# A change to a kernel

A Trainium2 kernel in Tile. Each change is traced through the code before it is run; then its result is given, and at the end why.

## The inputs

From the reference program:

~~~python
D_MODEL = 1024
BATCH = 1
SEQ = 1024
DEPTH = 1
DEC_BATCH = 1
DEC_SEQ = 32
PAST_LEN = 512
CHUNK = 64
N_META = 16
Q_BLOCK = 128
SB_HEADS = 8
SB_HEAD_DIM = 64
SB_WIDTH = SB_HEADS * SB_HEAD_DIM
HG_HEADS = 4
HG_HEAD_DIM = 128
HG_WIDTH = HG_HEADS * HG_HEAD_DIM
D_FF = 2816
EPS = 1e-6
IN_SPLITS = [SB_WIDTH, SB_WIDTH, SB_WIDTH, HG_WIDTH, HG_WIDTH, HG_WIDTH, HG_WIDTH, D_MODEL, D_MODEL]
N_IN = sum(IN_SPLITS)
kernel_name = 'streaming_stickbreak_hgrn2_macaron'
_drawn_inputs = setup_inputs
def setup_inputs(seed: int = 0) -> dict:
    key = jax.random.key(seed)
    ks = jax.random.split(key, 32)
    nrm = lambda k, s, sc: jax.random.normal(k, s, jnp.float32) * sc
    gain = lambda k, s: 1.0 + 0.02 * jax.random.normal(k, s, jnp.float32)
    L_cache = N_META + PAST_LEN
    return {
        'x_prompt': nrm(ks[0], (BATCH, SEQ, D_MODEL), 1.0),
        'x_sample': nrm(ks[1], (DEC_BATCH, DEC_SEQ, D_MODEL), 1.0),
        'cache_sb_k': nrm(ks[2], (DEPTH, DEC_BATCH, L_cache, SB_HEADS, SB_HEAD_DIM), 1.0),
        'cache_sb_v': nrm(ks[3], (DEPTH, DEC_BATCH, L_cache, SB_HEADS, SB_HEAD_DIM), 1.0),
        'state_hgrn': nrm(ks[4], (DEPTH, DEC_BATCH, HG_HEADS, HG_HEAD_DIM, HG_HEAD_DIM), 0.5),
        'meta_tokens': nrm(ks[5], (N_META, D_MODEL), 1.0),
        'ffn1_norm': gain(ks[6], (DEPTH, D_MODEL)),
        'ffn1_w_gate': nrm(ks[7], (DEPTH, D_MODEL, D_FF), D_MODEL ** -0.5),
        'ffn1_w_up': nrm(ks[8], (DEPTH, D_MODEL, D_FF), D_MODEL ** -0.5),
        'ffn1_w_down': nrm(ks[9], (DEPTH, D_FF, D_MODEL), D_FF ** -0.5),
        'mix_norm': gain(ks[10], (DEPTH, D_MODEL)),
        'w_in': nrm(ks[11], (DEPTH, D_MODEL, N_IN), D_MODEL ** -0.5),
        'b_gate': nrm(ks[12], (DEPTH, 2 * D_MODEL), 0.02),
        'hg_lb_logits': nrm(ks[13], (DEPTH + 1, HG_WIDTH), 0.1),
        'hg_out_norm': gain(ks[14], (DEPTH, HG_WIDTH)),
        'w_branch_a': nrm(ks[15], (DEPTH, SB_WIDTH, D_MODEL), SB_WIDTH ** -0.5),
        'w_branch_b': nrm(ks[16], (DEPTH, HG_WIDTH, D_MODEL), HG_WIDTH ** -0.5),
        'w_out': nrm(ks[17], (DEPTH, D_MODEL, D_MODEL), D_MODEL ** -0.5),
        'ffn2_norm': gain(ks[18], (DEPTH, D_MODEL)),
        'ffn2_w_gate': nrm(ks[19], (DEPTH, D_MODEL, D_FF), D_MODEL ** -0.5),
        'ffn2_w_up': nrm(ks[20], (DEPTH, D_MODEL, D_FF), D_MODEL ** -0.5),
        'ffn2_w_down': nrm(ks[21], (DEPTH, D_FF, D_MODEL), D_FF ** -0.5),
        'final_norm': gain(ks[22], (D_MODEL,)),
    }
def setup_inputs(seed=0):
    import zlib
    import numpy as np
    out = dict(_drawn_inputs(seed))
    spreads = {}
    factors = {'ffn1_norm': 5.47,
     'b_gate': 22.554,
     'hg_out_norm': 64.0,
     'ffn2_norm': 8.0,
     'final_norm': 7.965,
     'cache_sb_k': 8.0,
     'cache_sb_v': 6.738}
    for name, (base, spread) in spreads.items():
        noise = np.random.default_rng([zlib.crc32(name.encode()), seed]).standard_normal(out[name].shape)
        drawn = base * np.exp(spread * noise) if base else spread * noise
        out[name] = __import__('jax').numpy.asarray(drawn.astype(out[name].dtype))
    for name, factor in factors.items():
        out[name] = (out[name] * factor).astype(out[name].dtype)
    return out
~~~

## The kernel

This version passes the check below. Parts that the changes do not touch are left out, as marked.

~~~python
from contextlib import ExitStack
import numpy as np
import concourse.bass as bass
import concourse.tile as tile
from concourse import mybir
from concourse._compat import with_exitstack
F32 = mybir.dt.float32
F32R = mybir.dt.float32r
BF16 = mybir.dt.bfloat16
AF = mybir.ActivationFunctionType
ALU = mybir.AluOpType
AX = mybir.AxisListType
P = 128
D = 1024
KC = D // P
N_META = 16
SEQ = 1024
NS = 32
T = N_META + SEQ + NS
SAMP0 = N_META + SEQ
TT = ((0, 400), (400, 384), (784, 288))
TD = ((16, 384), (400, 384), (784, 288))
# ... lines 23 to 26 left out
HD = 64
HG = 4
L_CACHE = 528
EPS = 1e-6
NEG = -1.0e30
COL_QA, COL_KA, COL_VA, COL_ZF, COL_IH, COL_QH, COL_G, COL_GA, COL_GB = (
    0, 512, 1024, 1536, 2048, 2560, 3072, 3584, 4608)
BL = 32
GW = 384
LEVELS = (64, 32, 16, 8, 4, 2, 1)
NF = len(LEVELS) - 1
def _constants():
    ident = np.eye(P, dtype=np.float32)
# ... lines 40 to 42 left out
    sample = np.tile(causal[:NS, :NS], (4, 1))
    s = np.arange(BL)
    masks = []
    for L in LEVELS[2:]:
        same = (s[:, None] // (2 * L)) == (s[None, :] // (2 * L))
        left = (s[:, None] // L) % 2 == 0
        right = (s[None, :] // L) % 2 == 1
        masks.append((same & left & right).astype(np.float32))
    masks.append(np.eye(BL, dtype=np.float32))
    masks = np.tile(np.stack(masks, 1).reshape(BL, NF * BL), (4, 1))
    return np.ascontiguousarray(
        np.concatenate([ident, ones, causal, sample, masks], 1))
C_ID, C_ON, C_CA, C_SM, C_HG, C_END = 0, 128, 256, 384, 416, 416 + NF * BL
BANKS = {"mm": 2, "z": 4, "tr": 1, "o": 1}
def rev(ap):
    last = ap.ap[-1]
    return bass.AP(ap.tensor, ap.offset + (last[1] - 1) * last[0],
                   [list(x) for x in ap.ap[:-1]] + [[-last[0], last[1]]])
@with_exitstack
def tile_encoder_step(ctx, tc, x_prompt, x_sample, cache_k, cache_v, state_hgrn, meta_tokens,
                      ffn1_norm, ffn1_w_gate, ffn1_w_up, ffn1_w_down, mix_norm, w_in, b_gate,
                      hg_lb_logits, hg_out_norm, w_branch_a, w_branch_b, w_out,
# ... lines 65 to 71 stand in the diff
        load = A.preload_act_table_set(name).ins
        for i in table["used"]:
            tc.add_manual_dep(load, i.name, order, reason="table")
        table["set"], table["used"], table["name"] = load, [], name
    def act(out, in_, func, **more):
        i = A.activation(out, in_, func, **more).ins
        tc.add_manual_dep(i, table["set"].name, order, reason="table")
        table["used"].append(i)
    base = ctx.enter_context(tc.tile_pool(name="base", bufs=1))
    wp = ctx.enter_context(tc.tile_pool(name="wp", bufs=3))
    psum = ctx.enter_context(tc.tile_pool(name="psum", bufs=2, space=bass.MemoryType.PSUM))
    dram = ctx.enter_context(tc.tile_pool(name="dram", bufs=1, space=bass.MemoryType.DRAM))
    rot = [0]
    def bank(tag=None, rotate=False):
        if rotate:
            tag = ("mm", "z", "mm", "z", "tr", "z", "o", "z")[rot[0] % 8]
            rot[0] += 1
        return psum.tile([P, 512], F32, tag=tag, name=f"ps_{tag}", bufs=BANKS[tag])
    cst = base.tile([P, C_CA], F32, name="cst")
    nc.sync.dma_start(cst, const[:, :C_CA])
    cst2 = base.tile([P, C_END - C_CA], F32, name="cst2")
    ident = cst[:, C_ID:C_ID + P]
    causal = cst2[:, :P]
    smask = cst2[:, C_SM - C_CA:C_SM - C_CA + NS]
# ... lines 96 to 99 left out
    identb = base.tile([P, P], BF16, name="identb")
    causalb = base.tile([P, P], BF16, name="causalb")
    epsb = base.tile([P, 1], F32, name="epsb")
    V.memset(epsb, EPS)
    oneb = base.tile([P, 1], F32, name="oneb")
    V.memset(oneb, 1.0)
    functions("natural_log_exp_and_others")
    class Wide:
        def __init__(self, tag, dt):
            self.tiles = [base.tile([P, KC, n], dt, tag=f"{tag}{j}", name=f"{tag}{j}")
                          for j, (_, n) in enumerate(TT)]
# ... lines 111 to 117 left out
    def weights(parts, own=None):
        raw = wp.tile([P, D], F32, tag="raw", name="raw", bufs=2)
        n = 0
        for src, k in parts:
            m = src.shape[-1]
            dst = raw[:, n:n + k * m]
            if k > 1:
                nc.sync.dma_start(dst.rearrange("p (k m) -> p k m", k=k),
                                  src.rearrange("(k p) m -> p k m", p=P))
            else:
                nc.sync.dma_start(dst, src)
            n += k * m
        if own is None:
            hi = wp.tile([P, D], F32R, tag="whi", name="whi")
            lo = wp.tile([P, D], F32R, tag="wlo", name="wlo")
        else:
            hi, lo = own()
        A.activation(hi, raw, AF.Copy)
        V.tensor_tensor(lo, raw, hi.bitcast(F32), op=ALU.subtract)
        return hi, lo
    mark = [None]
    def products(ps, n, terms):
        last = len(terms) - 1
        for j, (wh, wl, xh, xl) in enumerate(terms):
            PE.matmul(ps[:, :n], wh, xh, start=(j == 0), stop=False)
            PE.matmul(ps[:, :n], wh, xl, start=False, stop=False)
            mark[0] = PE.matmul(ps[:, :n], wl, xh, start=False, stop=(j == last)).ins
    def ktile(w, k):
        return w[:, k * P:(k + 1) * P]
    def split(dst_h, dst_l, src):
        A.activation(dst_h, src, AF.Copy)
        V.tensor_tensor(dst_l, src, dst_h.bitcast(F32), op=ALU.subtract)
    width = [TW]
    def normalise(pool, srcs, xh, xl, j, R, t0, n):
# ... lines 152 to 158 left out
        for first, last, eng in ((0, 5, G), (5, KC, V)):
# ... lines 160 to 171 left out
        waiting.append(finish)
    waiting = []
    def finish_one():
        while waiting:
            waiting.pop(0)()
# ... lines 177 to 182 left out
        act(y, y, AF.Exp, scale=-0.5)
        G.tensor_tensor(ms, ms, y, op=ALU.mult)
        G.tensor_tensor(ms, ms, y, op=ALU.mult)
# ... lines 186 to 193 left out
    def ffn(pool, tiles, acc, xh, xl, R, w_gate, w_up, w_down, own, final, after, opening, later=None):
# ... lines 195 to 204 left out
            def gate(t0, n, tag=None):
                return dot(gh, gl, t0, n, tag)
# ... lines 207 to 250 left out
    xh, xl = big("xh", F32R), big("xl", F32R)
    R = base.tile([P, T], F32, tag="R", name="R")
    x1_dram = dram.tile([P, KC, T], F32, name="x1_dram")
    gate_dram = dram.tile([16, P, T], F32, name="gate_dram")
    with tc.tile_pool(name="f1", bufs=2) as pool:
        parts = [(meta_tokens, 0, N_META)]
# ... lines 257 to 261 left out
        def load(t0, n):
            loaded[t0] = []
            for src, c, r in parts:
                if t0 <= c < t0 + n:
                    tag = slots.pop(0)
                    xt = pool.tile([P, D], F32, tag=tag, name="xt", bufs=depth[tag])
                    nc.sync.dma_start(xt[:r], src)
                    loaded[t0].append((xt, c - t0, r))
# ... lines 270 to 325 left out
        def spread(r1, t0, n):
            ps = bank("z")
            diag = pool.tile([P, width[0]], F32, tag="tot", name="tot", bufs=2)
# ... lines 329 to 332 left out
        def own():
            hi = pool.tile([P, D], F32R, tag="dh", name="dh", bufs=2)
            lo = pool.tile([P, D], F32R, tag="dl", name="dl", bufs=2)
# ... lines 336 to 338 left out
        R1 = base.tile([P, T], F32, tag="R", name="R")
# ... lines 340 to 356 left out
        oab = big("acc", F32)
        xh, xl, R = xh1, xl1, R1
        def project(col, evac, tiles=TT):
            project_all([(col, evac)], tiles)
        def project_all(units, tiles=TT, rotate=False, between=None):
            ws = [weights([(w_in[0][:, col:col + P], KC)]) for col, _ in units]
            pending = []
            for t0, n in tiles:
                for (wh, wl), (_, evac) in zip(ws, units):
                    ps = bank("mm", rotate=rotate)
                    products(ps, n, [(ktile(wh, k), ktile(wl, k), xh[:, k, t0:t0 + n], xl[:, k, t0:t0 + n])
                                     for k in range(KC)])
                    if pending:
                        pending.pop()()
                    later = evac(ps, t0, n)
                    if later:
                        pending.append(later)
                if between:
                    between()
            if pending:
                pending.pop()()
        def zf_unit(h):
            def evac(ps, t0, n):
                z = oab[:, h, t0:t0 + n]
                V.tensor_tensor(z, ps[:, :n], R[:, t0:t0 + n], op=ALU.mult)
                act(z, z, AF.Sigmoid)
            return COL_ZF + h * P, evac
        project_all([zf_unit(h) for h in range(3)], TT, True, finish_one)
    def gate_units(pool, js):
        project_all([gate_spec(pool, j) for j in js], TD)
    def gate_unit(pool, j):
        gate_units(pool, [j])
    def gate_spec(pool, j):
        def evac(ps, t0, n):
            st = pool.tile([P, GW], F32, tag="gst", name="gst", bufs=2)
            V.tensor_tensor(st[:, :n], ps[:, :n], R[:, t0:t0 + n], op=ALU.mult)
# ... lines 393 to 400 stand in the diff
                st = pool.tile([P, GW], F32, tag="gst", name="gst", bufs=2)
                sg = oab[:, 4 + h, t0:t0 + n]
                V.tensor_tensor(sg, ps[:, :n], R[:, t0:t0 + n], op=ALU.mult)
                act(st[:, :n], sg, AF.Sigmoid)
                V.scalar_tensor_tensor(sg, sg, hgn[:, h:h + 1], st[:, :n], op0=ALU.mult, op1=ALU.mult)
            return COL_G + h * P, evac
        project_all([zf_unit(3)], TT, True)
        for h in range(HG):
            project_all([g_unit(h)], TD, True)
        functions("natural_log_exp_and_others")
        lmax = base.tile([P, HG], F32, name="lmax")
        V.tensor_tensor(lmax, lg[:, 0, :], lg[:, 1, :], op=ALU.max)
        for l in range(2):
            V.tensor_tensor(lg[:, l, :], lg[:, l, :], lmax, op=ALU.subtract)
        act(lg, lg, AF.Exp)
        lsum = base.tile([P, HG], F32, name="lsum")
        V.tensor_tensor(lsum, lg[:, 0, :], lg[:, 1, :], op=ALU.add)
        V.reciprocal(lsum, lsum)
        for l in range(2):
            V.tensor_tensor(lg[:, l, :], lg[:, l, :], lsum, op=ALU.mult)
        lb = base.tile([P, HG], F32, name="lb")
        V.tensor_tensor(lb, lg[:, 0, :], lg[:, 1, :], op=ALU.add)
        V.tensor_tensor(lb, lb, lg[:, 0, :], op=ALU.subtract)
        omlb = base.tile([P, HG], F32, name="omlb")
        V.tensor_scalar(omlb, lb, -1.0, 1.0, op0=ALU.mult, op1=ALU.add)
# ... lines 426 to 429 left out
        def head_units(h):
            qs, ivs, ims = heads.setdefault(h, ([], [], []))
# ... lines 432 to 436 left out
            def evac_i(ps, t0, n):
                ih = pool.tile([P, TW], F32, tag="ih", name="ih", bufs=2)
                V.tensor_tensor(ih[:, :n], ps[:, :n], R[:, t0:t0 + n], op=ALU.mult)
                def rows():
                    pt = bank("tr")
                    iv = pool.tile([P, GW], F32, tag="iv", name="iv", bufs=4)
                    r0, npr = (N_META if t0 == 0 else 0), (n // P)
# ... lines 444 to 456 left out
        def decays(f, kg, q, r0, wr, wf):
# ... lines 458 to 460 left out
            def pairs(a, o=0):
# ... lines 462 to 499 left out
            def halves(a, o=0):
                return a[:, o:o + wf].rearrange("p (n h l) -> p n h l", h=2, l=L)
# ... lines 502 to 523 left out
        for h in range(HG):
            qs, ivs, ims = heads.pop(h)
            S = None
            for g, (t0, n) in enumerate(TT):
# ... lines 528 to 542 left out
                kt = pool.tile([P, 4 * P], F32, tag="kt", name="kt", bufs=2)
# ... lines 544 to 551 left out
                def scores(pp, c, blocks):
                    for l in range(NF):
                        for i in range(blocks):
                            x = c + i * BL
                            fine = l < NF - 1
                            left = ms[l + 2][:, x:x + BL] if fine else kg[:, r0 + x:r0 + x + BL]
                            right = ms[l + 2][:, x:x + BL] if fine else q[:, x:x + BL]
                            PE.matmul(pp[i * BL:(i + 1) * BL, (l + 3) * BL:(l + 4) * BL], left, right,
                                      start=True, stop=True)
                    rows = blocks * BL
                    pm = pool.tile([P, NF * BL], F32, tag="pm", name="pm", bufs=2)
                    V.tensor_tensor(pm[:rows], pp[:rows, 3 * BL:(NF + 3) * BL], hmask[:rows], op=ALU.mult)
                    sd = pool.tile([P, BL], F32, tag="sd", name="sd", bufs=2)
                    V.tensor_reduce(sd[:rows], pm[:rows].rearrange("p (l t) -> p t l", l=NF), axis=AX.X, op=ALU.add)
                    return sd
                def chunk(j):
# ... lines 568 to 579 left out
                    for i in range(4):
                        rows = slice(i * BL, (i + 1) * BL)
                        (G if i < 2 else V).tensor_copy(sc[rows, rows], sd[rows])
                    return sc
                ready = [chunk(0), chunk(1)]
# ... lines 585 to 595 left out
                po = bank("o" if g % 2 == 0 else "z")
# ... lines 597 to 607 left out
                if g == 2:
# ... lines 609 to 614 left out
                    PE.matmul(po[:, c:c + NS], Sin, qe[:, c:c + NS], start=False, stop=True)
                    new = state()
                    V.scalar_tensor_tensor(new, Sin, total[1], pU[:, 3 * P:], op0=ALU.mult, op1=ALU.add)
                    nc.sync.dma_start(o_shg[0, 0, h], new)
                    nc.sync.dma_start(o_phg[0, 0, h], S)
                if fill[3 * h + g] == 2:
                    gate_unit(pool, units.pop(0))
                sq = pool.tile([P, GW], F32, tag="gst", name="sq", bufs=2)
                A.activation(sq[:, :wr], po[:, :wr], AF.Square)
                pn = bank("z")
                PE.matmul(pn[:, :wr], ones, sq[:, :wr], start=True, stop=True)
                xs = pool.tile([P, GW], F32, tag="xs", name="xs")
                y = pool.tile([P, GW], F32, tag="y", name="y")
                V.tensor_scalar(xs[:, :wr], pn[:, :wr], 1.0 / P, EPS, op0=ALU.mult, op1=ALU.add)
                act(y[:, :wr], xs[:, :wr], AF.Ln)
                act(y[:, :wr], y[:, :wr], AF.Exp, scale=-0.5)
                G.tensor_tensor(xs[:, :wr], xs[:, :wr], y[:, :wr], op=ALU.mult)
                G.tensor_tensor(xs[:, :wr], xs[:, :wr], y[:, :wr], op=ALU.mult)
                V.tensor_scalar(xs[:, :wr], xs[:, :wr], -0.5, 1.5, op0=ALU.mult, op1=ALU.add)
                G.tensor_tensor(y[:, :wr], y[:, :wr], xs[:, :wr], op=ALU.mult)
                V.tensor_tensor(y[:, :wr], y[:, :wr], po[:, :wr], op=ALU.mult)
                ob = oab[:, 4 + h, t0 + r0:t0 + n]
                G.tensor_tensor(ob, ob, y[:, :wr], op=ALU.mult)
                if fill[3 * h + g]:
# ... lines 639 to 840 stand in the diff
                        for j in range(4):
# ... lines 842 to 849 stand in the diff
            split(oh[:, k, t0:t0 + n], ol[:, k, t0:t0 + n], oab[:, k, t0:t0 + n])
    width[0] = GW
    with tc.tile_pool(name="f2", bufs=2) as pool:
        acc = big("acc", F32)
        for t0, n in TD:
            nc.sync.dma_start(acc[:, :, t0:t0 + n], x1_dram[:, :, t0:t0 + n])
        def merge(m):
            wh, wl = weights([(w_branch_a[0][:, m * P:(m + 1) * P], 4), (w_branch_b[0][:, m * P:(m + 1) * P], 4)])
            mh = pool.tile([P, T], F32R, tag="mh", name="mh", bufs=4)
            ml = pool.tile([P, T], F32R, tag="ml", name="ml", bufs=4)
            ga = pool.tile([P, T], F32, tag="ga", name="ga")
            gb = pool.tile([P, T], F32, tag="gb", name="gb")
            for j, g in ((m, ga), (8 + m, gb)):
                nc.sync.dma_start(g[:, N_META:], gate_dram[j, :, N_META:])
                act(g[:, N_META:], g[:, N_META:], AF.Sigmoid, bias=bg[:, j:j + 1])
            for t0, n in TD:
                s = slice(t0, t0 + n)
                for k0, g in ((0, ga), (4, gb)):
                    ps = bank(rotate=True)
                    products(ps, n, [(ktile(wh, k), ktile(wl, k), oh[:, k, s], ol[:, k, s])
                                     for k in range(k0, k0 + 4)])
                    V.tensor_tensor(g[:, s], ps[:, :n], g[:, s], op=ALU.mult)
                G.tensor_tensor(ga[:, s], ga[:, s], gb[:, s], op=ALU.add)
                split(mh[:, s], ml[:, s], ga[:, s])
            return mh, ml
        xh2, xl2 = big("xh", F32R), big("xl", F32R)
        R2 = base.tile([P, T], F32, tag="R", name="R")
# ... lines 877 to 884 left out
        def out_block(cs, mids, last):
            ws = [weights([(w_out[0][c * P:(c + 1) * P, :], 1)]) for c in cs]
            def one(m, t0, n):
# ... lines 888 to 910 left out
        ready = [0]
        def after2(t0, n):
            while ready[0] < 9:
# ... lines 914 to 928 left out
                rs = pool.tile([P, 1], F32, tag="rs", name="rs")
# ... lines 930 to 940 left out
        def opening(gate, up, finish):
# ... lines 942 to 944 left out
            with tc.issue_after(mark[0]):
                waiting.pop(0)()
# ... lines 947 to 964 left out
    arrays, args = {}, []
# ... lines 966 to 975 left out
~~~

## The check

Each version is built for the chip and then run in the instruction-level simulator with its race detector on. The run must end, and the outputs must be finite and agree with the reference within bounds. A version can fail by a data race, a semaphore race, a deadlock, NaN or inf, wrong values, a read of memory that it has not written, or a refusal by the build. The simulator fills memory that was never written with NaN and refuses most reads of bytes that still belong to an earlier tile. Tile gives a tile its slot at its first write; tiles of one tag take their slots in the order in which the code first writes them, while other ready work may be reordered; a deadlock over slots is found when the kernel is built.

## Change 1, to the kernel above

~~~diff
--- before.py
+++ after.py
@@ -65,7 +65,20 @@
                       ffn2_norm, ffn2_w_gate, ffn2_w_up, ffn2_w_down, final_norm, const,
                       y_prompt, y_sample, o_pk, o_pv, o_phg, o_sk, o_sv, o_shg):
     nc = tc.nc
-    V, A, G, PE = nc.vector, nc.scalar, nc.gpsimd, nc.tensor
+    V, A, G = nc.vector, nc.scalar, nc.gpsimd
+    class InOrder:
+        on, last = False, None
+        def queue(self, made):
+            if self.on:
+                if self.last is not None:
+                    tc.add_manual_dep(made.ins, self.last.name, order, reason="order")
+                self.last = made.ins
+            return made
+        def matmul(self, *args, **more):
+            return self.queue(nc.tensor.matmul(*args, **more))
+        def transpose(self, *args, **more):
+            return self.queue(nc.tensor.transpose(*args, **more))
+    PE = InOrder()
     table = {"set": None, "used": []}
     order = mybir.DependencyInfo(mybir.DependencyClass.NoSync, mybir.DependencyReason.DATA)
     def functions(name):
@@ -393,8 +406,7 @@
             nc.sync.dma_start(gate_dram[j, :, t0:t0 + n], st[:, :n])
         return COL_GA + j * P, evac
     units = list(range(16))
-    fill = (1, 1, 1, 1, 1, 1, 1, 1, 1, 1, 1, 0)
-    between = (0, 0, 1, 2)
+    fill = (1, 0, 1, 1, 0, 1, 1, 0, 1, 1, 1, 0)
     with tc.tile_pool(name="hg", bufs=1) as pool:
         def g_unit(h):
             def evac(ps, t0, n):
@@ -639,202 +651,204 @@
                     gate_unit(pool, units.pop(0))
     V.tensor_copy(identb, ident)
     V.tensor_copy(causalb, causal)
+    functions("sigmoid_and_others")
     with tc.tile_pool(name="at", bufs=1) as pool:
-        pairs, samp = {}, {}
-        def raw(p, col, c, tiles=TT):
-            f = pool.tile([P, T], F32, tag="raw", name="raw", bufs=3)
-            def evac(ps, t0, n):
-                V.scalar_tensor_tensor(f[:, t0:t0 + n], ps[:, :n], c, R[:, t0:t0 + n],
-                                       op0=ALU.mult, op1=ALU.mult)
-            project_all([(col + p * P, evac)], tiles, p == 0)
-            return f
+        ends = pool.tile([P, 2 * NS], F32, name="ends")
+        G.memset(ends, 0.0)
         def keep(f):
             t = pool.tile([P, NS], F32, tag="keep", name="keep", bufs=8)
             A.activation(t, f[:, SAMP0:SAMP0 + NS], AF.Copy)
             return t
-        def pair_q(p):
-            f = raw(p, COL_QA, HD ** -0.5, TD)
-            pairs[p] = [f]
-            samp[p] = [keep(f)]
-        def pair_k(p):
-            f = raw(p, COL_KA, 1.0)
-            pairs[p].append(f)
-            samp[p].append(keep(f))
-        def pair_v(p):
-            f = raw(p, COL_VA, 1.0)
-            vt = pool.tile([P, 9, P], F32, tag="vt", name="vt", bufs=2)
-            vs = pool.tile([NS, P], F32, tag="vs", name="vs", bufs=4)
-            rows_out(p, pairs[p][1], o_pk, o_sk, None, None)
-            rows_out(p, f, o_pv, o_sv, vt, vs)
-            pairs[p].append(vt)
-            samp[p].append(vs)
-        def halves(f, spans, name):
-            hi = pool.tile([P, SAMP0], F32R, tag=name + "h", name=name + "h")
-            lo = pool.tile([P, SAMP0], F32R, tag=name + "l", name=name + "l")
-            return [(hi, lo, f, a, b) for a, b in spans]
-        def rows_out(p, src, dp, ds, vt, vs):
-            hs = slice(2 * p, 2 * p + 2)
-            for g in range(2):
-                ps = bank("tr" if p else "z")
-                for j in range(4):
-                    c = N_META + g * 512 + j * P
-                    PE.transpose(ps[:, j * P:(j + 1) * P], src[:, c:c + P], ident)
-                if vt is not None:
-                    dst = vt[:, 4 * g:4 * g + 4, :]
+        def fine(p):
+            out = []
+            for name in "qk":
+                out.append([pool.tile([P, SEQ], F32R, tag=name + x, name=name + x) for x in "hl"])
+            for a, b in ((0, 400), (400, 784), (784, SEQ)):
+                for name, (hi, lo) in zip("qk", out):
+                    f = raws[p][name]
+                    split(hi[:, a:b], lo[:, a:b], f[:, a:b])
+            return out
+        def weigh(parts, n, carry):
+            rows = parts[-1][0].stop
+            left = pool.tile([P, 513], F32, tag="left", name="left", bufs=4)
+            at = pool.tile([P, 512], F32, tag="aa", name="aa", bufs=4)
+            st = left[:, 512 - n:512]
+            for r, z in parts:
+                act(st[r], z, AF.Sigmoid, scale=-1.0)
+                act(at[r, :n], z, AF.Sigmoid)
+            if carry is None:
+                G.memset(left[:rows, 512:], 1.0)
+            else:
+                G.tensor_copy(left[:rows, 512:], carry[:rows])
+            one = oneb[:rows, 0:1].to_broadcast([rows, n])
+            V.tensor_tensor_scan(rev(st[:rows]), rev(st[:rows]), one,
+                                 1.0 if carry is None else carry[:rows], op0=ALU.mult, op1=ALU.mult)
+            V.tensor_tensor(at[:rows, :n], at[:rows, :n], left[:rows, 513 - n:], op=ALU.mult)
+            return at, left[:, 512 - n:513 - n]
+        def flip(at, rows, cols, tag="tr"):
+            ps = bank(tag)
+            for j, (c, w) in enumerate(cols):
+                PE.transpose(ps[:w, j * rows:(j + 1) * rows], at[:rows, c:c + w], ident[:rows, :rows])
+            out = pool.tile([P, 512], F32, tag="aT", name="aT", bufs=2)
+            for w in sorted({w for _, w in cols}):
+                of = [j for j, c in enumerate(cols) if c[1] == w]
+                x, y = of[0] * rows, (of[-1] + 1) * rows
+                if w == P:
+                    A.activation(out[:, x:y], ps[:, x:y], AF.Copy)
                 else:
-                    dst = pool.tile([P, 4, P], F32, tag="kt", name="kt", bufs=1)
-                A.activation(dst, ps.rearrange("p (j c) -> p j c", c=P), AF.Copy)
-                r0 = N_META + g * 512
+                    V.tensor_copy(out[:w, x:y], ps[:w, x:y])
+            return out
+        raws, values_of, hilo, samp = {}, {}, {}, {}
+        class Whole:
+            def __init__(self, p, i, k0, k1, carry, group):
+                self.p, self.i, self.k0, self.k1, self.carry, self.group = p, i, k0, k1, carry, group
+                self.n = k1 - k0
+                self.diag = k1 == P * (i + 1)
+                self.cols = [(c, P) for c in range(0, self.n, P)]
+            def scores(self):
+                p, w = self.p, self.n
+                if p not in hilo:
+                    hilo[p] = fine(p)
+                (qh, ql), (kh, kl) = hilo[p]
+                zps = [bank("z"), bank("z")]
+                qc, kc = slice(self.i * P, (self.i + 1) * P), slice(self.k0, self.k1)
+                for j, (a, b) in enumerate(((qh, kh), (qh, kl), (ql, kh))):
+                    for e in range(2):
+                        rs = slice(e * HD, (e + 1) * HD)
+                        PE.matmul(zps[e][:, :w], a[rs, qc], b[rs, kc], start=(j == 0),
+                                  stop=(j == 2 and not self.diag))
+                if self.diag:
+                    for e in range(2):
+                        PE.matmul(zps[e][:, w - P:w], identb, causalb, start=False, stop=True)
+                self.at = []
                 for e in range(2):
-                    nc.sync.dma_start(
-                        dp[0, 0, r0:r0 + 512, 2 * p + e, :].rearrange("(j r) c -> r j c", r=P),
-                        dst[:, :, e * HD:(e + 1) * HD])
-            ps = bank("tr" if p else "z")
-            PE.transpose(ps[:N_META, :P], src[:, 0:N_META], ident)
-            PE.transpose(ps[:NS, P:2 * P], src[:, SAMP0:SAMP0 + NS], ident)
-            if vt is not None:
-                dm, dsm = vt[:N_META, 8, :], vs
-            else:
-                dm = pool.tile([N_META, P], F32, tag="km", name="km")
-                dsm = pool.tile([NS, P], F32, tag="ks", name="ks")
-            V.tensor_copy(dm, ps[:N_META, :P])
-            V.tensor_copy(dsm, ps[:NS, P:2 * P])
-            nc.sync.dma_start(dp[0, 0, 0:N_META, hs, :].rearrange("r h c -> r (h c)"), dm)
-            nc.sync.dma_start(ds[0, 0, :, hs, :].rearrange("r h c -> r (h c)"), dsm)
-        pair_q(0)
-        pair_k(0)
-        pair_v(0)
-        for p in range(4):
-            qf, kf, vt = pairs.pop(p)
-            qsp = halves(qf, ((16, 400), (400, 784), (784, 1040)), "q")
-            ksp = halves(kf, ((0, 400), (400, 784), (784, 1040)), "k")
-            for parts in zip(qsp, ksp):
-                for hi, lo, f, a, b in parts:
-                    split(hi[:, a:b], lo[:, a:b], f[:, a:b])
-            (qh, ql), (kh, kl) = qsp[0][:2], ksp[0][:2]
-            def weigh(zp, rows, n, carry):
-                zz = zp[:rows, :n]
-                ab = pool.tile([P, 512], F32, tag="ab", name="ab", bufs=2)
-                A.activation(ab[:rows, :n], zz, AF.Abs)
-                act(ab[:rows, :n], ab[:rows, :n], AF.Exp, scale=-1.0)
-                act(ab[:rows, :n], ab[:rows, :n], AF.Ln, bias=oneb[:rows])
-                V.scalar_tensor_tensor(ab[:rows, :n], zz, 0.0, ab[:rows, :n], op0=ALU.max, op1=ALU.add)
-                sm = pool.tile([P, 512], F32, tag="sm", name="sm", bufs=3)
-                one = oneb[:rows, 0:1].to_broadcast([rows, n])
-                V.tensor_tensor_scan(rev(sm[:rows, :n]), one, rev(ab[:rows, :n]),
-                                     0.0 if carry is None else carry[:rows, 0:1], op0=ALU.mult, op1=ALU.add)
-                at = pool.tile([P, 512], F32, tag="aa", name="aa", bufs=2)
-                V.tensor_tensor(at[:rows, :n], zz, sm[:rows, :n], op=ALU.subtract)
-                act(at[:rows, :n], at[:rows, :n], AF.Exp)
-                return at, sm
-            def flip(at, rows, cols):
-                ps = bank("tr")
-                for j, (c, w) in enumerate(cols):
-                    PE.transpose(ps[:w, j * P:j * P + rows], at[:rows, c:c + w], ident[:rows, :rows])
-                out = pool.tile([P, 512], F32, tag="aT", name="aT", bufs=2)
-                full = [j for j, (c, w) in enumerate(cols) if w == P]
-                part = [j for j, (c, w) in enumerate(cols) if w < P]
-                if full:
-                    lo, hi = min(full), max(full) + 1
-                    if rows == P:
-                        V.tensor_copy(out[:, lo * P:hi * P], ps[:, lo * P:hi * P])
-                    else:
-                        for j in full:
-                            V.tensor_copy(out[:, j * P:j * P + rows], ps[:, j * P:j * P + rows])
-                for j in part:
-                    w = cols[j][1]
-                    V.tensor_copy(out[:w, j * P:j * P + rows], ps[:w, j * P:j * P + rows])
-                return out
-            for i in range(8):
-                n = N_META + P * (i + 1)
-                if i < 3:
-                    pieces = [(0, n)]
-                elif i < 7:
-                    pieces = [(400, n), (0, 400)]
-                else:
-                    pieces = [(656, n), (400, 656), (0, 400)]
-                if i % 4 == 0:
-                    po = bank("o")
-                oc = (i % 4) * P
-                carry = [None, None]
-                for k0, k1 in pieces:
-                    w = k1 - k0
-                    cols = [] if k0 else [(0, N_META)]
-                    cols += [(c, P) for c in range(0 if k0 else N_META, w, P)]
-                    zps = [bank("z"), bank("z")]
-                    diag = k1 == n
-                    qc, kc = slice(N_META + i * P, N_META + (i + 1) * P), slice(k0, k1)
-                    for j, (a, b) in enumerate(((qh, kh), (qh, kl), (ql, kh))):
-                        for e in range(2):
-                            rs = slice(e * HD, (e + 1) * HD)
-                            PE.matmul(zps[e][:, :w], a[rs, qc], b[rs, kc], start=(j == 0),
-                                      stop=(j == 2 and not diag))
-                    if diag:
-                        for e in range(2):
-                            PE.matmul(zps[e][:, w - P:w], identb, causalb, start=False, stop=True)
-                    aTs = []
+                    at, self.carry[e] = weigh([(slice(0, P), zps[e][:, :w])], w, self.carry[e])
+                    self.at.append(at)
+            def flips(self):
+                self.aT = [flip(at, P, self.cols, tag) for at, tag in zip(self.at, ("tr", "z"))]
+            def values(self):
+                if "po" not in self.group:
+                    self.group["po"] = bank("o")
+                po, oc, i, p = self.group["po"], (self.i % 4) * P, self.i, self.p
+                vt = values_of[p]
+                for j, (c, _) in enumerate(self.cols):
                     for e in range(2):
-                        at, carry[e] = weigh(zps[e], P, w, carry[e])
-                        aTs.append(flip(at, P, cols))
-                    for j, (c, kw) in enumerate(cols):
-                        vi = 8 if kw < P else (k0 + c - N_META) // P
-                        for e in range(2):
-                            rs = slice(e * HD, (e + 1) * HD)
-                            PE.matmul(po[rs, oc:oc + P], vt[:kw, vi, rs], aTs[e][:kw, j * P:(j + 1) * P],
-                                      start=(k1 == n and j == 0), stop=(k0 == 0 and j == len(cols) - 1))
-                if p < 3 and i in (2, 4, 6):
-                    (pair_q, pair_k, pair_v)[i // 2 - 1](p + 1)
-                if i % 4 == 3:
-                    q0, cut = N_META + (i - 3) * P, 384 if i == 3 else 256
+                        rs = slice(e * HD, (e + 1) * HD)
+                        PE.matmul(po[rs, oc:oc + P], vt[:, (self.k0 + c) // P, rs],
+                                  self.aT[e][:, j * P:(j + 1) * P],
+                                  start=(self.diag and j == 0), stop=(self.k0 == 0 and j == len(self.cols) - 1))
+                if i % 4 == 3 and self.k0 == 0:
+                    q0, cut = (i - 3) * P, 400 if i == 3 else 272
                     A.activation(oab[:, p, q0:q0 + cut], po[:, :cut], AF.Copy)
                     A.activation(oab[:, p, q0 + cut:q0 + 512], po[:, cut:], AF.Copy)
-            for _ in range(between[p]):
-                gate_unit(pool, units.pop(0))
-        for p in range(4):
-            hs = slice(2 * p, 2 * p + 2)
-            qs, ks, vs = samp[p]
-            kc = pool.tile([P, 5, P], F32, tag="raw", name="kc", bufs=3)
-            vc = pool.tile([P, 5, P], F32, tag="vt", name="vc", bufs=2)
-            for dst, src in ((kc, cache_k), (vc, cache_v)):
+        class Ends:
+            rows = slice(0, 2 * NS)
+            def __init__(self, p, k0, k1, carry, group):
+                self.p, self.k0, self.k1, self.carry, self.group = p, k0, k1, carry, group
+                self.n = k1 - k0
+                self.cols = [(c, min(P, self.n)) for c in range(0, self.n, P)]
+            def scores(self):
+                qf, kf = (raws[self.p][x] for x in "qk")
+                rows, n = self.rows, self.n
+                if self.k1 == SAMP0:
+                    for e in range(2):
+                        rs = slice(e * HD, (e + 1) * HD)
+                        A.activation(ends[rs, e * NS:(e + 1) * NS], qf[rs, SAMP0 - NS:SAMP0], AF.Copy)
+                zp = bank("z")
+                PE.matmul(zp[rows, :n], ends, kf[:, self.k0:self.k1], start=True, stop=True)
+                z = zp[rows, :n]
+                if n < P:
+                    z = pool.tile([2 * NS, N_META], F32, tag="zend", name="zend")
+                    V.tensor_tensor(z, zp[rows, :n], smask[rows, N_META:], op=ALU.add)
+                self.at, self.carry[0] = weigh([(rows, z)], n, self.carry[0])
+            def flips(self):
+                self.aT = flip(self.at, 2 * NS, self.cols)
+            def values(self):
+                if "po" not in self.group:
+                    self.group["po"] = bank("o")
+                po, vt = self.group["po"], values_of[self.p]
+                for j, (c, w) in enumerate(self.cols):
+                    for e in range(2):
+                        rs = slice(e * HD, (e + 1) * HD)
+                        x = j * 2 * NS + e * NS
+                        PE.matmul(po[rs, :NS], vt[:w, (self.k0 + c) // P, rs], self.aT[:w, x:x + NS],
+                                  start=(self.k1 == SAMP0), stop=(self.k0 == 0 and j == len(self.cols) - 1))
+                if self.k0 == 0:
+                    A.activation(oab[:, self.p, SEQ:SAMP0], po[:, N_META:NS], AF.Copy)
+        class Cached:
+            n = 256
+            def __init__(self, p, both):
+                self.p, self.both = p, both
+            def scores(self):
+                p = self.p
+                kc = pool.tile([P, 5, P], F32, tag="raw", name="kc", bufs=3)
+                self.load(kc, cache_k)
+                self.kcT = pool.tile([P, L_CACHE], F32, tag=("qh", "ql", "kh", "kl")[p], name="kcT")
+                ps = bank("tr")
+                for j in range(4):
+                    PE.transpose(ps[:, j * P:(j + 1) * P], kc[:, j, :], ident)
+                A.activation(self.kcT[:, 0:512], ps, AF.Copy)
+                ps = bank("z")
+                PE.transpose(ps[:, :N_META], kc[:N_META, 4, :], ident[:N_META, :N_META])
+                V.tensor_copy(self.kcT[:, 512:528], ps[:, :N_META])
+                if p < 2:
+                    self.vc()
+            def load(self, dst, src):
+                p = self.p
                 for e in range(2):
                     nc.sync.dma_start(dst[:, 0:4, e * HD:(e + 1) * HD],
                                       src[0, 0, 0:512, 2 * p + e, :].rearrange("(j r) c -> r j c", r=P))
-                nc.sync.dma_start(dst[0:N_META, 4, :], src[0, 0, 512:528, hs, :].rearrange("r h c -> r (h c)"))
-            kcT = pool.tile([P, L_CACHE], F32, tag="qh", name="kcT")
-            ps = bank("tr")
-            for j in range(4):
-                PE.transpose(ps[:, j * P:(j + 1) * P], kc[:, j, :], ident)
-            A.activation(kcT[:, 0:512], ps, AF.Copy)
-            ps = bank("z")
-            PE.transpose(ps[:, :N_META], kc[:N_META, 4, :], ident[:N_META, :N_META])
-            V.tensor_copy(kcT[:, 512:528], ps[:, :N_META])
-            if p % 2 == 0:
-                zs = pool.tile([P, 560], F32, tag="kt", name="zs")
-            for e in range(2):
-                rs = slice(e * HD, (e + 1) * HD)
-                r0 = 64 * (p % 2) + 32 * e
-                zp = bank("z")
-                PE.matmul(zp[r0:r0 + 32, :512], qs[rs], kcT[rs, 0:512], start=True, stop=True)
-                V.tensor_copy(zs[r0:r0 + 32, 0:512], zp[r0:r0 + 32, :512])
-                zp = bank("z")
-                PE.matmul(zp[r0:r0 + 32, :N_META], qs[rs], kcT[rs, 512:528], start=True, stop=True)
-                PE.matmul(zp[r0:r0 + 32, N_META:N_META + NS], qs[rs], ks[rs], start=True, stop=True)
-                V.tensor_copy(zs[r0:r0 + 32, 512:528], zp[r0:r0 + 32, :N_META])
-                V.tensor_tensor(zs[r0:r0 + 32, 528:560], zp[r0:r0 + 32, N_META:N_META + NS],
-                                smask[r0:r0 + 32, :], op=ALU.add)
-            samp[p] = (vc, vs)
-            if p % 2 == 1:
+                nc.sync.dma_start(dst[0:N_META, 4, :],
+                                  src[0, 0, 512:528, 2 * p:2 * p + 2, :].rearrange("r h c -> r (h c)"))
+            def vc(self):
+                tag, n = ("vt", 2) if self.p < 2 else ("raw", 3)
+                t = pool.tile([P, 5, P], F32, tag=tag, name="vc", bufs=n)
+                self.load(t, cache_v)
+                self.both["vc"].append(t)
+            def flips(self):
+                p, both = self.p, self.both
+                qs, ks, vs = (samp[p][x] for x in "qkv")
+                if p % 2 == 0:
+                    both["zs"] = pool.tile([P, 560], F32, tag="kt", name="zs")
+                zs = both["zs"]
+                both["vs"].append(vs)
+                for e in range(2):
+                    rs = slice(e * HD, (e + 1) * HD)
+                    r0 = 64 * (p % 2) + 32 * e
+                    zp, ze = bank("z"), bank("z")
+                    PE.matmul(zp[r0:r0 + 32, :512], qs[rs], self.kcT[rs, 0:512], start=True, stop=True)
+                    PE.matmul(ze[r0:r0 + 32, :N_META], qs[rs], self.kcT[rs, 512:528], start=True, stop=True)
+                    PE.matmul(ze[r0:r0 + 32, N_META:N_META + NS], qs[rs], ks[rs], start=True, stop=True)
+                    V.tensor_copy(zs[r0:r0 + 32, 512:528], ze[r0:r0 + 32, :N_META])
+                    V.tensor_tensor(zs[r0:r0 + 32, 528:560], ze[r0:r0 + 32, N_META:N_META + NS],
+                                    smask[r0:r0 + 32, :], op=ALU.add)
+                    V.tensor_copy(zs[r0:r0 + 32, 0:512], zp[r0:r0 + 32, :512])
+                if p % 2 == 1:
+                    a1, carry = weigh([(slice(0, P), zs[:, 512:560])], 48, None)
+                    a0, _ = weigh([(slice(0, P), zs[:, 0:512])], 512, carry)
+                    both["at"] = a1, a0
+            def values(self):
+                if self.p >= 2:
+                    self.vc()
+        class Sample:
+            n = 256
+            def __init__(self, p, both):
+                self.p, self.both = p, both
+            def scores(self):
+                pass
+            def flips(self):
+                a1, a0 = self.both["at"]
+                self.T = (flip(a1, P, [(0, N_META), (N_META, NS)]),
+                          flip(a0, P, [(c, P) for c in range(0, 512, P)], "z"))
+            def values(self):
                 po = bank("o")
-                a1, carry = weigh(zs[:, 512:560], P, 48, None)
-                T1 = flip(a1, P, [(0, N_META), (N_META, NS)])
-                a0, _ = weigh(zs[:, 0:512], P, 512, carry)
-                T0 = flip(a0, P, [(c, P) for c in range(0, 512, P)])
-                for pp_ in (p - 1, p):
-                    vc_, vs_ = samp.pop(pp_)
+                T1, T0 = self.T
+                for x in range(2):
+                    pp_, vc_, vs_ = self.p + x, self.both["vc"][x], self.both["vs"][x]
+                    oc = x * NS
                     for e in range(2):
                         rs = slice(e * HD, (e + 1) * HD)
-                        r0 = 64 * (pp_ % 2) + 32 * e
-                        oc = (pp_ % 2) * NS
+                        r0 = 64 * x + 32 * e
                         out = po[rs, oc:oc + NS]
                         PE.matmul(out, vs_[:, rs], T1[:NS, P + r0:P + r0 + 32], start=True, stop=False)
                         PE.matmul(out, vc_[:N_META, 4, rs], T1[:N_META, r0:r0 + 32], start=False, stop=False)
@@ -842,8 +856,125 @@
                             PE.matmul(out, vc_[:, j, rs], T0[:, j * P + r0:j * P + r0 + 32],
                                       start=False, stop=(j == 3))
                     V.tensor_copy(oab[:, pp_, SAMP0:SAMP0 + NS], po[:, oc:oc + NS])
-        gate_units(pool, units)
-    functions("sigmoid_and_others")
+        def projected(p, name):
+            f = pool.tile([P, T], F32, tag="raw", name="raw", bufs=3)
+            col, c = {"q": (COL_QA, HD ** -0.5), "k": (COL_KA, 1.0), "v": (COL_VA, 1.0)}[name]
+            def evac(ps, t0, n):
+                V.scalar_tensor_tensor(f[:, t0:t0 + n], ps[:, :n], c, R[:, t0:t0 + n],
+                                       op0=ALU.mult, op1=ALU.mult)
+            def done():
+                kept = samp.setdefault(p, {})
+                if name != "v":
+                    raws.setdefault(p, {})[name], kept[name] = f, keep(f)
+                    return rows_out(p, f, o_pk, o_sk, None, None) if name == "k" else []
+                vt = pool.tile([P, 9, P], F32, tag="vt", name="vt", bufs=2)
+                vs = pool.tile([NS, P], F32, tag="vs", name="vs", bufs=4)
+                values_of[p] = vt
+                kept["v"] = vs
+                return rows_out(p, f, o_pv, o_sv, vt, vs)
+            return col + p * P, evac, TT, done
+        def gate(j):
+            return gate_spec(pool, j) + (TD, lambda: [])
+        def rows_out(p, src, dp, ds, vt, vs):
+            hs = slice(2 * p, 2 * p + 2)
+            kt = [None]
+            def block(g):
+                ps = bank("mm")
+                for j in range(4):
+                    c = g * 512 + j * P
+                    PE.transpose(ps[:, j * P:(j + 1) * P], src[:, c:c + P], ident)
+                if vt is not None:
+                    dst = vt[:, 4 * g:4 * g + 4, :]
+                else:
+                    dst = pool.tile([P, 4, P], F32, tag="kt", name="kt", bufs=1)
+                A.activation(dst, ps.rearrange("p (j c) -> p j c", c=P), AF.Copy)
+                r0 = g * 512
+                for e in range(2):
+                    nc.sync.dma_start(
+                        dp[0, 0, r0:r0 + 512, 2 * p + e, :].rearrange("(j r) c -> r j c", r=P),
+                        dst[:, :, e * HD:(e + 1) * HD])
+            def ends_():
+                ps = bank("mm")
+                PE.transpose(ps[:N_META, :P], src[:, SEQ:SAMP0], ident)
+                PE.transpose(ps[:NS, P:2 * P], src[:, SAMP0:SAMP0 + NS], ident)
+                if vt is not None:
+                    dm, dsm = vt[:N_META, 8, :], vs
+                else:
+                    dm = pool.tile([N_META, P], F32, tag="km", name="km")
+                    dsm = pool.tile([NS, P], F32, tag="ks", name="ks")
+                V.tensor_copy(dm, ps[:N_META, :P])
+                V.tensor_copy(dsm, ps[:NS, P:2 * P])
+                nc.sync.dma_start(dp[0, 0, SEQ:SAMP0, hs, :].rearrange("r h c -> r (h c)"), dm)
+                nc.sync.dma_start(ds[0, 0, :, hs, :].rearrange("r h c -> r (h c)"), dsm)
+            return [lambda: block(0), lambda: block(1), ends_]
+        def stream(makers):
+            specs = {}
+            def ready(j):
+                if j < len(makers) and j not in specs:
+                    spec = makers[j]()
+                    specs[j] = spec, weights([(w_in[0][:, spec[0]:spec[0] + P], KC)])
+            ready(0)
+            for j in range(len(makers)):
+                (_, evac, tiles, done), (wh, wl) = specs.pop(j)
+                for x, (t0, n) in enumerate(tiles):
+                    ps = bank("mm")
+                    products(ps, n, [(ktile(wh, k), ktile(wl, k), xh[:, k, t0:t0 + n], xl[:, k, t0:t0 + n])
+                                     for k in range(KC)])
+                    evac(ps, t0, n)
+                    if x == 0:
+                        ready(j + 1)
+                    yield done() if x == len(tiles) - 1 else []
+        def pair_units(p):
+            return [lambda name=name: projected(p, name) for name in "vkq"]
+        def run_chunk(source, late):
+            for work in next(source):
+                late.append(work)
+        pieces = []
+        for p in range(4):
+            carry, group = [None], {}
+            pieces += [Ends(p, k0, k1, carry, group) for k0, k1 in ((SEQ, SAMP0), (512, SEQ), (0, 512))]
+            for i in range(8):
+                if i % 4 == 0:
+                    group = {}
+                carry, n = [None, None], P * (i + 1)
+                pieces += [Whole(p, i, k0, k1, carry, group) for k0, k1 in ([(0, n)] if i < 4 else [(512, n), (0, 512)])]
+        both = [{"vc": [], "vs": []} for _ in range(2)]
+        pieces += [Cached(p, both[p // 2]) for p in range(4)] + [Sample(2 * x, both[x]) for x in range(2)]
+        late = []
+        first = stream(pair_units(0))
+        for _ in range(9):
+            run_chunk(first, late)
+        todo = [12, 12, 12, 3 * (len(units) - 4), 3]
+        gates = [lambda j=j: gate(j) for j in units]
+        fill = stream([u for p in range(1, 4) for u in pair_units(p) + [gates.pop(0)]] + gates)
+        PE.on = True
+        while late:
+            late.pop(0)()
+        stages = [[x for x in pieces if getattr(x, "p", 0) == p and isinstance(x, (Whole, Ends))] for p in range(4)]
+        stages.append(pieces[-6:])
+        share = {}
+        for count, stage in zip(todo, stages):
+            total, acc_, given = sum(x.n for x in stage), 0, 0
+            for x in stage:
+                acc_ += x.n
+                upto = (count * acc_ + total // 2) // total if x is not stage[-1] else count
+                share[id(x)] = upto - given
+                given = upto
+        AHEAD = 2
+        for x in pieces[:AHEAD]:
+            x.scores()
+        for s in range(len(pieces) + 1):
+            if s:
+                pieces[s - 1].values()
+            if s < len(pieces):
+                pieces[s].flips()
+                if s + AHEAD < len(pieces):
+                    pieces[s + AHEAD].scores()
+                if late:
+                    late.pop(0)()
+                for _ in range(share[id(pieces[s])]):
+                    run_chunk(fill, late)
+        PE.on = False
     oh, ol = big("xh", F32R), big("xl", F32R)
     for t0, n in TD:
         for k in range(KC):
~~~

### Trace

1. Hunks in order.
 - `PE` becomes `InOrder`, which chains matmuls and transposes while `on`.
 - `fill` now sums to 8, and `between` goes.
 - `functions("sigmoid_and_others")` moves ahead of pool `at`.
 - `weigh` becomes a sigmoid product (tags `left` 4, `aa` 4), and `flip` packs by `rows`.
 - Classes `Whole`, `Ends`, `Cached` and `Sample` use banks z/tr/o and tags raw, vt, kt, qh..kl, aT.
 - `projected`, `rows_out` (bank mm) and `stream` interleave projections; a piece loop with `AHEAD = 2` drives everything.

2. `InOrder`. `tc.add_manual_dep(made.ins, self.last.name, ...)` has the same direction as `act`, where the activation names the load it follows. So each matmul follows the previous one, in code order. `order` is bound before the first call. `products` takes `.ins` of the returned `made`, which still exists.

3. Does `weigh` compute the same weights? Old: exp(z_j − sum over k≥j of softplus), i.e. sigmoid(z_j) times the product over k>j of sigmoid(−z_k). New, n=128: `st` is columns 384..511, column 512 holds 1 or the carry. The reversed scan makes column 384+j the product over k≥j; `left[:rows, 513 - n:]` starts at 385, giving k>j. The carry is column 384, the whole product. At n=512 the span is 0..512 of 513. A masked z of −1e30 gives factors 1 and 0, both finite. The scan is in place, same element in and out.

4. Token order. Keys are now blocked from column 0, not 16. Whole i covers queries 128i..128i+127, with the triangle on the last 128 keys. `Ends` takes queries 1008..1039, keeping `po[:, N_META:NS]`, i.e. 1024..1039. Its last 16 keys use `smask[rows, N_META:]`: row 16+r against column 16+c, the right triangle. Rows 0..15 see future keys but are discarded. Evacuation cuts are 400 and 512+272=784, the `Wide` boundaries. Outputs: rows 0..511, 512..1023, 1024..1039. q is now projected over `TT`, so its columns 0..15 are written.

5. Were all operands written? `ends` is zeroed by `G.memset`, then its two diagonal blocks are copied; the off blocks stay zero. `vt[:w, 8]` is read with w=16, and `dm` writes exactly those. Ends `flip` with rows=64 puts block j at 64j; `x = j*2*NS + e*NS` agrees. Sample T1 has blocks at 0 and 128, read as `r0` and `P + r0`. `zs` has four 32-row groups filled before the odd `weigh`.

6. PSUM flags. `start` clears a bank's bits on its quadrants, not its data, as the Trainium skill's PSUM page states. In `po`, query block i ends at `k0 == 0` before block i+1 starts, and the chain holds that order. The e halves occupy partitions 0..63 and 64..127, separate quadrants. In `Whole.scores` the two K=64 row tiles go to separate banks `zps[0]`, `zps[1]`; likewise `zp`/`ze` per e. No different row tiles write one bank concurrently there.

7. Chunk counts. Sixteen units less 8 leaves 8. The stream has 9 projections, 3 gates, then 5 gates: 17 units, 51 chunks. `todo` = 12+12+12+12+3 = 51, so `next` never runs out.

8. Are `raws[1]` entries ready when piece 15 (Ends, p=1) is scored at s=13? A stage totals 1040+1280+3328=5648. Through s=12 the sum is 4624: (12·4624+2824)//5648 = 10 chunks, and q1 needs 9. Ready. v1 finishes at s=4, its rows run at s=5..7; k1 finishes at s=8, its rows at 9..11. `vt` is needed at s=16.

9. Slots in `raw` (3): k1 takes q0's or k0's slot at chunk index 3, after s=4. The last readers of these two are Ends piece 2 (s=0, k0 only) and `fine(0)` (s=1). Later stages shift alike. At the end kc0..kc3 take A, B, C, A; vc2 and vc3 take B and C after kc1 and kc2 were transposed.

10. Rotation of the others. `aa`: pieces s+1 and s+2 hold two each, 4 of 4; the end pair a1,a0 twice is also 4. `aT`: two, read by `values(s-1)` before `flips(s)`. `left`: the carry is two tiles back. Bank o: each group evacuates before the next allocation. `kt`: zs follows the k rows, and the only late chunks are gates.

11. Suspicion: deadlock in `vt` (2 slots)? vt0..vt3 take A, B, A, B; vc0 takes A at s=58 after vt2 ended. vc1 takes B at s=59, yet `values(59)` reads vt3 at s=60. The first write of vc1 is a DMA. The matmuls between are transposes of kc1 and gate products, which need `raw` and weights, not vc1. `values(59)` needs nothing from vc1, and ready work may pass the waiting load, so vc1 merely waits. No cycle; vc1 is first read in Sample0 at s=65.

12. Tags qh..kl: `fine(1)` at s=16 follows the last p=0 scores at s=12; kcT at s=58 follows the last at s=57.

13. Activation table. The new load follows recorded uses of the old set through `table["used"]`. All `act` calls in `at` are Sigmoid; Copy goes by `A.activation`, and the Trainium skill's ScalarE page puts copy in every set. `gate_spec` uses no table function.

14. Space in bytes. Pool `at`: ends 256, keep 1024, raw 12864, q/k 16384, left 4×2080=8320, aa 8192, aT 4096, vt 9216, vs 2048, kt 2240, km and ks 1024, gst 3072, zend 64: 68800. Base printed: three Wides 102912, R 4288, wp 32768, constants and masks about 3008: 142976. Sum 211776 against about 208 KiB (on the Trainium skill's SBUF page). The small base tiles left out have about 1,200; the printed names suggest a few hundred. Growth is 2240 over the old pool. Tight, but not shown to overflow.

15. Operand legality. GpSimd touches only SBUF (`ends`, `left`, carry). `zend` has one PSUM and one SBUF input at partition 0; the `zs` adds keep `r0` on both inputs. PSUM is written by PE only.

16. Weighing. Nothing printed gives a race, unwritten read or wrong index. The riskiest access is vc1's load into vt3's slot; it is closed because `values(59)` and the matmuls before it use nothing of vc1. The narrow SBUF total is the main residual doubt. The forecast is a pass.

Verdict before the run: it passes the check (chance of passing: 77 in 100).

### Result

The version passed the check. It also gave the right result on a Trainium2 chip.

## Why change 1 passed

A near version read memory that it had not written, or went out of bounds:

~~~text
RuntimeError: Attempt to read data for sbuf tensor vt_13001 (id: 1041) accessed memory that's potentially conflicting with
  - f_11605 (line 546, id: 880)
~~~

From that version to this one (the hunks that bear on the fault; 4 others are left out):

~~~diff
--- before.py
+++ after.py
@@ -863,14 +864,12 @@
                                        op0=ALU.mult, op1=ALU.mult)
             def done():
-                if name == "k":
-                    raws[p], samp[p] = [None, f], [None, keep(f)]
-                    return rows_out(p, f, o_pk, o_sk, None, None)
-                if name == "q":
-                    raws[p][0], samp[p][0] = f, keep(f)
-                    return []
+                kept = samp.setdefault(p, {})
+                if name != "v":
+                    raws.setdefault(p, {})[name], kept[name] = f, keep(f)
+                    return rows_out(p, f, o_pk, o_sk, None, None) if name == "k" else []
                 vt = pool.tile([P, 9, P], F32, tag="vt", name="vt", bufs=2)
                 vs = pool.tile([NS, P], F32, tag="vs", name="vs", bufs=4)
                 values_of[p] = vt
-                samp[p].append(vs)
+                kept["v"] = vs
                 return rows_out(p, f, o_pv, o_sv, vt, vs)
             return col + p * P, evac, TT, done
@@ -927,5 +926,5 @@
                     yield done() if x == len(tiles) - 1 else []
         def pair_units(p):
-            return [lambda name=name: projected(p, name) for name in "kqv"]
+            return [lambda name=name: projected(p, name) for name in "vkq"]
         def run_chunk(source, late):
             for work in next(source):
@@ -946,6 +945,7 @@
         for _ in range(9):
             run_chunk(first, late)
-        todo = [9, 9, 9, 3 * (len(units) - 1), 3]
-        fill = stream([u for p in range(1, 4) for u in pair_units(p)] + [lambda j=j: gate(j) for j in units])
+        todo = [12, 12, 12, 3 * (len(units) - 4), 3]
+        gates = [lambda j=j: gate(j) for j in units]
+        fill = stream([u for p in range(1, 4) for u in pair_units(p) + [gates.pop(0)]] + gates)
         PE.on = True
         while late:
~~~

The place most easily broken is `values_of[p]`: `projected` publishes `vt` as soon as v's last chunk runs, but `rows_out` fills it through three `late` items, one popped per step.

For p=1 the first reader is `Ends` piece 15, whose `values()` at s=16 reads `vt[:16, 8]`. With `"vkq"` and 12 chunks, v1's third chunk falls at s=4 ((12·1424+2824)//5648 = 3). `block(0)`, `block(1)` and `ends_` then run at s=5, 6 and 7, nine steps early.

The near version had `"kqv"` and `todo` of 9. Chunk 9 needs a sum of 5335; through s=13 it is 5136, so v1 ended at s=14. The rows ran at s=15, 16 and 17, and `ends_`, which writes `vt[:N_META, 8, :]`, came after the s=16 read.

The message reports a `vt` read over bytes of `f_11605`. That line is not printed; likely `f` is an earlier `hg` tile and `vt_13001` is v1's. The deciding order is in the code: `ends_` is coded after the read, and Tile orders a read only behind writes traced before it. Either edit alone is not run: with `"vkq"` and 9, q1 would be missing at s=13.

The trace in hindsight. Step 8 decided it: v1's rows at s=5..7 against the need at s=16, which recounts correctly.

The slot counts in steps 9 to 12, the 51 chunks of step 7 and the 211776 bytes of step 14 all recount as written.

Step 14's "a few hundred" is a guess about left-out base tiles; the build settles that space sufficed. Step 11's claim that ready work may pass the waiting `vc1` load is also settled by the build, and the chip result covers this run. Step 16 named `vc1` as riskiest, while the near fault lay in the `vt` rows that step 8 had closed.

To carry over. When writes are deferred into a queue drained one item per loop step, compute the step of the last deferred write and of the first read for each tile slice, including the small tail slice.
